# A change to a kernel

A Trainium2 kernel in Tile. Each change is traced through the code before it is run; then its result is given, and at the end why.

## The inputs

From the reference program:

~~~python
D_MODEL = 1024
BATCH = 1
SEQ = 256
DEPTH = 1
DEC_BATCH = 1
DEC_SEQ = 256
PAST_LEN = 128
N_META = 16
SSM_HEADS = 16
SSM_HEAD_DIM = 64
D_SSM = SSM_HEADS * SSM_HEAD_DIM
SSM_GROUPS = 2
HEADS_PER_GROUP = SSM_HEADS // SSM_GROUPS
D_STATE = 128
D_CONV = 5
D_CONV_CH = D_SSM + 2 * SSM_GROUPS * D_STATE
CHUNK = 128
META_PAD = CHUNK - N_META
MLA_HEADS = 8
QK_NOPE_DIM = 64
QK_ROPE_DIM = 32
V_HEAD_DIM = 64
Q_LORA_RANK = 384
KV_LORA_RANK = 256
D_ATTN = MLA_HEADS * V_HEAD_DIM
ROPE_THETA = 10000.0
Q_BLOCK = 128
D_MIX = D_SSM + D_ATTN
SPLIT_Z = D_SSM
SPLIT_XBC = SPLIT_Z + D_CONV_CH
SPLIT_DT = SPLIT_XBC + 2 * SSM_HEADS
SPLIT_CQ = SPLIT_DT + Q_LORA_RANK
SPLIT_CKV = SPLIT_CQ + KV_LORA_RANK
D_IN_PROJ = SPLIT_CKV + QK_ROPE_DIM
PEER_HEADS = 8
N_KEYS = 128
N_EXPERTS = N_KEYS * N_KEYS
PEER_TOPK = 16
D_KEY = 256
D_SUBKEY = D_KEY // 2
PEER_BLOCK = 256
DEEPNORM_ALPHA = (2.0 * DEPTH) ** 0.25
DEEPNORM_BETA = (8.0 * DEPTH) ** -0.25
EPS = 1e-5
~~~

The reference program's inputs, by name, type and shape:

~~~text
x_prompt: float32 [1, 256, 1024]
x_sample: float32 [1, 256, 1024]
meta_tokens: float32 [16, 1024]
ln_in_g: float32 [1024]
ln_in_b: float32 [1024]
w_in: float32 [1, 1024, 3264]
conv_w: float32 [1, 5, 1536]
conv_b: float32 [1, 1536]
dt_bias_fwd: float32 [1, 16]
dt_bias_bwd: float32 [1, 16]
a_log_fwd: float32 [1, 16]
a_log_bwd: float32 [1, 16]
d_skip: float32 [1, 16]
ssm_norm_g: float32 [1, 1024]
q_norm_g: float32 [1, 384]
w_uq: float32 [1, 384, 768]
kv_norm_g: float32 [1, 256]
w_ukv: float32 [1, 256, 1024]
attn_norm_g: float32 [1, 512]
w_out: float32 [1, 1536, 1024]
ln1_g: float32 [1, 1024]
ln1_b: float32 [1, 1024]
peer_w_query: float32 [1, 1024, 2048]
peer_sub_keys: float32 [1, 2, 8, 128, 128]
peer_u: float32 [1, 16384, 1024]
peer_v: float32 [1, 16384, 1024]
ln2_g: float32 [1, 1024]
ln2_b: float32 [1, 1024]
~~~

## The kernel

This version passes the check below. Parts that the changes do not touch are left out, as marked.

~~~python
import itertools
import math
from contextlib import ExitStack
import concourse.bass as bass
import concourse.tile as tile
from concourse import mybir
F32 = mybir.dt.float32
F32R = mybir.dt.float32r
I32 = mybir.dt.int32
F16 = mybir.dt.float16
U32 = mybir.dt.uint32
AF = mybir.ActivationFunctionType
OP = mybir.AluOpType
AX = mybir.AxisListType
PSUM = bass.MemoryType.PSUM
D = 1024
NM = 16
L = 272
T = 256
HS = 16
HA = 8
KEYS = 128
EPS = 1e-5
ALPHA = 2.0 ** 0.25
NCAND = 80
BIG = -3.0e38
GT = 0
ND = 384
GSC = 2.0 ** 14
GBB = 2
RES = 2
SPILL = 8
SP0 = 1
UPR = 2
RAWS = 3
GROWS = 5
NL = 4
VB, WHB = 2, 4
WARM, WARM_LN = 2, 2
GS = 0
TC = {"schedule_with_timeline_sim": True}
GDOWN, GUP, GLATE = 1.0, 2.0, 1.25
FIN = 116
EROWS, MRATE = 4, 0.8
HP = 400
RM, RS2, RM3, RS3, Q0 = 0.6, 0.6, 1.0, 0.7, 13
BANKS = (((3, 4, 5, 6), (), (0, 1, 2), (), (7,)), ((3, 4, 5), (6, 7), (0, 1, 2), (), (0, 1, 2)),
         ((3, 4, 5), (6, 7), (), (0, 1), (2,)), ((3, 4, 5), (6, 7), (0, 1), (), (2,)),
         ((3, 4), (6, 7), (2, 5), (0, 1), ()), ((3, 4, 5), (6, 7), (0, 1, 2), (), ()))
DEL = (3, 2)
SSA, SSM, SSX, SSY = "pd", "p", "p", "p"
WBUF = (3, 2)
ARAW = 3
# ... lines 54 to 56 left out
TILES = ((0, 16), (16, 128), (144, 128))
def build(ctx, tc, i, o):
    nc = tc.nc
    const = ctx.enter_context(tc.tile_pool(name="const", bufs=1))
    small = ctx.enter_context(tc.tile_pool(name="small", bufs=2))
    dram = ctx.enter_context(tc.tile_pool(name="dram", bufs=1, space=bass.MemoryType.DRAM))
    blk = ctx.enter_context(tc.tile_pool(name="blk", bufs=1))
    def pool(name, bufs, side="left", space=None):
        kw = {"space": space} if space is not None else {"side": side}
        return tc.tile_pool(name=name, bufs=bufs, reuse_waits="tile", **kw)
    def bcast_row(ap, n):
        return bass.AP(tensor=ap.tensor, offset=ap.offset, ap=[[0, 128], [1, n]])
    def cload(name, shape, src, eng=None):
        t = const.tile(shape, F32, name=name)
        (eng or nc.sync).dma_start(t, src)
        return t
# ... lines 73 to 75 left out
    sst = ExitStack()
    wst = ctx.enter_context(pool("wst", 1, "right"))
# ... lines 78 to 91 left out
    def ln_load(t):
        x = lnp.tile([128, D], F32, name="xin")
        nc.sync.dma_start(x, i[f"x{t // 2}"][(t % 2) * 128:(t % 2 + 1) * 128])
        return x
    eps = const.tile([128, 1], F32, name="eps")
    nc.vector.memset(eps, EPS)
    warm = small.tile([128, 1], F32, name="warm")
    nc.scalar.activation(warm, eps, AF.Sqrt)
    xin0.append(ln_load(0))
    xm = lnp.tile([128, 128], F32, name="xm", bufs=1)
    nc.scalar.dma_start(xm, i["meta"].rearrange("t (s d) -> (t s) d", s=8))
    for n, v in (("g", "ln_in_g"), ("b", "ln_in_b")):
        lnc["m" + n] = lnp.tile([128, 128], F32, name="m" + v, bufs=1)
# ... lines 105 to 108 left out
    for n, v in (("g", "ln_in_g"), ("b", "ln_in_b")):
        lnc[n] = lnp.tile([128, D], F32, name=v, bufs=1)
# ... lines 111 to 117 left out
    rope = ph.tile([128, L], F32, name="rope")
    nc.gpsimd.dma_start(rope, i["rope"])
    ones = const.tile([128, 128], F32, name="ones")
    nc.vector.memset(ones, 1.0)
    hd = [dram.tile([128, D], F32, name=f"hd{t}") for t in range(4)]
    zd = [dram.tile([128, D], F32, name=f"zd{t}") for t in range(4)]
    x1d = [dram.tile([128, D], F32, name=f"x1d{t}") for t in range(4)]
    gd = dram.tile([16, 128, ND // 16, 128], F32, name="gd")
    turn = {}
    def eng(phase, pattern):
        n = turn[phase] = turn.get(phase, -1) + 1
        return {"d": nc.vector, "p": nc.gpsimd}[pattern[n % len(pattern)]]
    def stream(src, n, lo_eng, own=None):
        p, x, nr, nb, W = own or (wst, "w", *WBUF, 1024)
        raw = p.tile([128, W], F32, name=x + "raw", bufs=nr)
        nc.sync.dma_start(raw[:, :n], src)
        hi = p.tile([128, W], F32R, name=x + "hi", bufs=nb)
        lo = p.tile([128, W], F32R, name=x + "lo", bufs=nb)
        nc.scalar.copy(hi[:, :n], raw[:, :n])
        lo_eng.tensor_tensor(lo[:, :n], raw[:, :n], hi[:, :n], op=OP.subtract)
        return hi[:, :n], lo[:, :n]
    raws = itertools.cycle(("wraw", "whi", "wraw", "wlo", "wraw", "whi", "wlo"))
    def whole(src, n, own=None):
        p, x, nr, W = own or (wst, None, None, 1024)
        name = next(raws) if own is None else x
        raw = p.tile([128, W], F32, name=name, bufs=nr or WBUF[name != "wraw"])
        nc.sync.dma_start(raw[:, :n], src)
        return raw[:, :n]
    def mm1(out, parts, n_done=0, n_all=None):
        n_all = n_all or len(parts)
        for n, (a, b) in enumerate(parts, n_done):
            nc.tensor.matmul(out, a, b, start=(n == 0), stop=(n == n_all - 1))
    def mm3(out, parts, n_done=0, n_all=None):
        n_all = n_all or 3 * len(parts)
        n = n_done
        for ah, al, bh, bl in parts:
            for a, b in ((ah, bh), (ah, bl), (al, bh)):
                nc.tensor.matmul(out, a, b, start=(n == 0), stop=(n == n_all - 1))
                n += 1
    def newton(out, w, P, n):
        v, t, y = (w[:P, q, :n] for q in range(3))
        nc.vector.tensor_single_scalar(t.bitcast(I32), v.bitcast(I32), 1, op=OP.logical_shift_right)
        nc.vector.tensor_scalar(y.bitcast(I32), t.bitcast(I32), -1.0, float(0x5F3759DF), op0=OP.mult, op1=OP.add)
        for it in range(3):
            if n == 1:
                nc.vector.scalar_tensor_tensor(t, y, v, y, op0=OP.mult, op1=OP.mult)
            else:
                nc.vector.tensor_tensor(t, y, v, op=OP.mult)
                nc.vector.tensor_tensor(t, t, y, op=OP.mult)
            nc.vector.tensor_scalar(t, t, -0.5, 1.5, op0=OP.mult, op1=OP.add)
            nc.vector.tensor_tensor(out if it == 2 else y, y, t, op=OP.mult)
    def rstd_of(out, ms, P, scale, n=1):
        w = small.tile([128, 3, 2], F32, name="nr")
        nc.vector.tensor_scalar(w[:P, 0, :n], ms, scale, EPS, op0=OP.mult, op1=OP.add)
        newton(out, w, P, n)
    def rstd_act(out, var, P):
        nc.scalar.activation(out, var, AF.Sqrt, bias=eps[:P], scale=1.0)
        nc.vector.reciprocal(out, out)
    def ln_stats(x, act=False):
        st = small.tile([128, 2, 6], F32, name="ln_st")
        mv = small.tile([128, 2], F32, name="ln_mv")
        rs = small.tile([128, 1], F32, name="ln_rs", bufs=4)
        P = 128
# ... lines 181 to 187 left out
        return mv, rs
    def layer_norm(dst, x, P, g, b, stats=None):
        mv, rs = stats or ln_stats(x)
        for c in range(2):
            cl = slice(c * 512, (c + 1) * 512)
            nc.vector.scalar_tensor_tensor(dst[:P, cl], x[:P, cl], mv[:P, 0:1], g[:P, cl], op0=OP.subtract, op1=OP.mult)
            nc.vector.scalar_tensor_tensor(dst[:P, cl], dst[:P, cl], rs[:P], b[:P, cl], op0=OP.mult, op1=OP.add)
    def transpose_split(pt, src, P, k0, dsts):
        for j in range(4):
            nc.tensor.transpose(pt[:, j, :P], src[:P, (k0 + j) * 128:(k0 + j + 1) * 128], ident[:P, :P])
        for hi, lo in dsts:
            nc.scalar.copy(hi, pt[:, :, :P])
            nc.vector.tensor_tensor(lo, pt[:, :, :P], hi, op=OP.subtract)
    def transpose_all(pt, src, k0, dst):
        for j in range(4):
            nc.tensor.transpose(pt[:, j], src[:, (k0 + j) * 128:(k0 + j + 1) * 128], ident)
        nc.scalar.copy(dst, pt)
    def transpose_gain(pt, src, k0, dst, g):
        for j in range(4):
            nc.tensor.transpose(pt[:, j], src[:, (k0 + j) * 128:(k0 + j + 1) * 128], ident)
        nc.vector.tensor_tensor(dst, pt, g.to_broadcast([128, 4, 128]), op=OP.mult)
    def blk_tile(shape):
        return blk.tile(shape, F32, name="blk", bufs=4)
    xbc = [blk_tile([128, 12, L])]
    yn = [blk_tile([128, 12, T])]
    misc = [ph.tile([128, L], F32, name="misc0")]
    pp = ctx.enter_context(pool("pp", 1, space=PSUM))
    def banks(*ns):
        it = itertools.cycle(ns)
        return lambda: pp.tile([128, 512], F32, name=f"bank{next(it)}")
    pu_bank = banks(0, 1)
    sets, held = {}, {}
    def phase(n):
        for k, b in enumerate(BANKS[n]):
            if b != held.get(k):
                held[k] = b
                sets[k] = banks(*b)
    def pm():
        return sets[2]()
    def at():
        return sets[0]()
    def sa():
        return sets[1]()
    def wa():
        return sets[3]()
    def mp():
        return sets[4]()
    phase(0)
    def quad(p):
        return p.rearrange("p (a b) -> p a b", a=4)
    hT = [(q.tile([128, 8, L], F32R, name=f"hT{s}"), blk.tile([128, 8, L], F32R, name="blk", bufs=4))
          for s, q in ((0, pha), (1, phb))]
    cqkv = {}
    def ln_meta():
        st = small.tile([128, 6], F32, name="lm_st")
        mv = small.tile([128, 4], F32, name="lm_mv")
        nc.vector.bn_stats(st, xm)
        nc.vector.bn_aggr(mv[:, 0:2], st)
        pt = at()
# ... lines 247 to 251 left out
        rs = small.tile([128, 1], F32, name="ln_rs", bufs=4)
# ... lines 253 to 255 left out
        pt = at()
        nc.tensor.transpose(pt[:, :128], xm, ident)
        for hi, lo in hT:
# ... lines 259 to 261 left out
    def ln_in(ts):
# ... lines 263 to 271 left out
        for t in ts:
            h = lnp.tile([128, D], F32, name="hln")
# ... lines 274 to 280 left out
    KT = ((0, 96), (96, 96), (192, 80))
    sc = 1.0 / math.sqrt(96.0)
    AOWN = (mw, "araw", ARAW, 512)
    def mla(s):
        for _ in range(DEL[s]):
            yield 1
        cn, rs = cqkv[s]
        dg = mw.tile([96, 96], F32, name="dg", bufs=1)
# ... lines 289 to 292 left out
        Rk = mw.tile([64, L], F32, name="sq", bufs=1)
        nc.scalar.copy(Rk, pR[:64, :L])
        scr = small.tile([128, 2], F32, name="scr")
        nc.vector.tensor_scalar(scr, rs[:, 0:2], sc, None, op0=OP.mult)
        kT = md.tile([128, HA, L], F32, name="kT")
        V = md.tile([96, 3, 512], F32, name="V")
# ... lines 299 to 319 left out
        ob = [mw.tile([128, 512], F32, name="ob") for _ in range(2)]
        for h in range(HA):
# ... lines 322 to 324 left out
            qT = mw.tile([128, T], F32, name="qT")
            nc.scalar.copy(qT[0:64], pq[0:64, :T])
            nc.vector.tensor_tensor(qT[64:128], pq[64:128, :T], rope[64:128, NM:], op=OP.mult)
            for t in range(2):
                ps = at()
                nc.tensor.matmul(ps[:, :L], qT[:, t * 128:(t + 1) * 128], kT[:, h], start=True, stop=True)
                mx = small.tile([128, 2], F32, name="mx")
                nc.vector.tensor_reduce(mx[:, 0:1], ps[:, :L], axis=AX.X, op=OP.max)
                nc.vector.tensor_scalar(mx[:, 0:1], mx[:, 0:1], scr[:, t:t + 1], -1.0, op0=OP.mult, op1=OP.mult)
                Pm = mw.tile([128, 288], F32, name="Pm")
# ... lines 335 to 339 left out
                PT = mw.tile([96, 3, 128], F32, name="PT")
                nc.scalar.copy(PT, p2[:96, :384].rearrange("p (a b) -> p a b", a=3))
                rv = small.tile([128, 1], F32, name="rv")
# ... lines 343 to 348 left out
        r = small.tile([128, 2], F32, name="mlr")
        for t in range(2):
            jk = mw.tile([128, 512], F16, name="sq", bufs=1)
# ... lines 352 to 357 left out
    def gate(s, c):
# ... lines 359 to 362 left out
        for t in range(2):
# ... lines 364 to 366 left out
            th = phw.tile([128, L], F32, name="th", bufs=2)[:, :256]
            nc.scalar.activation(th, pz, AF.Tanh, scale=0.5)
            zt = phw.tile([128, L], F32, name="cv")[:, :256]
# ... lines 370 to 372 left out
    def win(s):
        H, Lo = hT[s]
        for u in (W1 if s else W0):
# ... lines 376 to 381 left out
            if u < 12:
                cv = phw.tile([128, L], F32, name="cv")
# ... lines 384 to 389 left out
                th = phw.tile([128, L], F32, name="th", bufs=2)
# ... lines 391 to 394 left out
            else:
                k = u - 13
                if k == 0:
                    cqkv[s] = ph.tile([128, 5, L], F32, name="cn"), small.tile([128, 5], F32, name="rs")
# ... lines 399 to 402 left out
                sq = phw.tile([128, L], F32, name="sq", bufs=3)
# ... lines 404 to 413 left out
                if k == 4:
                    w = small.tile([128, 3, 5], F32, name="nrq")
# ... lines 416 to 420 left out
    def step(gen, n=1):
        for _ in range(n):
            if next(gen, None) is None:
                return False
        return True
    def mix(main, *others):
        acc = [0.0] * len(others)
        n = 0
        for _ in main:
            for q, (g, rate) in enumerate(others):
                acc[q] += rate
                while acc[q] >= 1.0:
                    acc[q] -= 1.0
                    step(g)
    ss_p = []
    ssp, sse = {}, {}
    def ssd_prep(s):
        pb_ = sa if s else at
        def tmp():
            if s:
                return ss_p[1].tile([128, 512], F32, name="A2", bufs=1)
            return phw.tile([128, L], F32, name="cv")
        dt = sp.tile([128, 3, 32], F32, name="dt")
        dA = sp.tile([128, 3, 32], F32, name="dA")
        nc.gpsimd.memset(dt, 0.0)
        pt = pb_()
# ... lines 447 to 475 left out
        rd = dram.tile([HS, 512], F32, name=f"rd{s}")
# ... lines 477 to 486 left out
        cs = sp.tile([128, 8, 32], F32, name="cs")
        ex = sp.tile([128, 8, 32], F32, name="ex")
# ... lines 489 to 494 left out
        ex0 = sp.tile([NM, 2, 32], F32, name="ex0")
        nc.scalar.activation(ex0, pc0[:NM, :64].rearrange("p (a b) -> p a b", a=2), AF.Exp)
        xw = sp.tile([128, 4, HS], F32, name="xw")
# ... lines 498 to 502 left out
    def ssd(s):
        sd, sw = ss_p
        X = xbc[s]
# ... lines 506 to 508 left out
        yg = [sd.tile([128, D], F32, name=f"y{j}") for j in range(2)]
        ss = small.tile([128, 2, 2], F32, name="ss")
        for g in range(2):
            Bt, Ct = X[:, 8 + g], X[:, 10 + g]
            raw, mf, mb = [], {}, {}
            for j, (c0, P) in enumerate(TILES):
                pb = sa()
                nc.tensor.matmul(pb[:P, :256], Bt[:, c0:c0 + P], Ct[:, NM:], start=True, stop=True)
                r = sw.tile([128, 256], F32, name=f"cb{j}", bufs=1)
                nc.scalar.copy(r[:P], pb[:P, :256])
                raw.append(r)
                if j:
                    dcol = slice((j - 1) * 128, j * 128)
                    mf[j] = sw.tile([128, 128], F32, name=f"mf{j}", bufs=1)
                    mb[j] = sw.tile([128, 128], F32, name=f"mb{j}", bufs=1)
# ... lines 524 to 526 left out
            for j, (c0, P) in enumerate(TILES):
# ... lines 528 to 530 left out
                xx = sw.tile([128, 512], F32, name=f"xt{j}", bufs=1)
# ... lines 532 to 534 left out
            def scaled(j, w):
                P = TILES[j][1]
                t = sw.tile([128, 512], F32, name="xs_s")
                eng("ssx", SSX).tensor_tensor(t[:P].rearrange("p (h d) -> p h d", h=8),
                                        xt[j][:P].rearrange("p (h d) -> p h d", h=8),
                                        w[:P, hs, None].to_broadcast([P, 8, 64]), op=OP.mult)
                return t
            for j in (1, 2):
                dcol = slice((j - 1) * 128, j * 128)
                pd = sa()
                for q in range(2):
                    R = sw.tile([128, 4, 2, 128], F32, name="R", bufs=1)
                    nc.sync.dma_start(R, bass.AP(tensor=rd.tensor,
                                                 offset=rd.offset + (g * 8 + q * 4) * 512 + (j - 1) * 128,
                                                 ap=[[0, 128], [256, 8], [1, 128]]))
                    A = sw.tile([128, 4, 128], F32, name="A")
                    A2 = quad(sw.tile([128, 512], F32, name="A2", bufs=1))
                    Dm = sw.tile([128, 4, 128], F32, name="Dm")
                    for hh in range(4):
                        h = g * 8 + q * 4 + hh
                        cf = cs[:, (j - 1) * 4, h:h + 1]
                        cb = cs[:, (j - 1) * 4 + 1, HS + h:HS + h + 1]
                        nc.scalar.activation(A[:, hh], R[:, hh, 0], AF.Relu, bias=cf, scale=-1.0)
                        nc.vector.tensor_scalar(A2[:, hh], R[:, hh, 1], cb, 0.0, op0=OP.subtract, op1=OP.max)
                        nc.scalar.activation(Dm[:, hh], mf[j], AF.Copy, scale=dt[:, j, h:h + 1])
                        nc.vector.scalar_tensor_tensor(Dm[:, hh], mb[j], dt[:, j, HS + h:HS + h + 1], Dm[:, hh],
                                                       op0=OP.mult, op1=OP.add)
                    eng("ssa", SSA).tensor_tensor(A, A, A2, op=OP.add)
                    nc.scalar.activation(A, A, AF.Exp, scale=-1.0)
                    eng("ssm", SSM).tensor_tensor(A, A, Dm, op=OP.mult)
                    for hh in range(4):
                        sl = slice((q * 4 + hh) * 64, (q * 4 + hh + 1) * 64)
                        nc.tensor.matmul(pd[:, sl], A[:, hh], xt[j][:, sl], start=True, stop=True)
                    yield 1
                pf = sa()
                x0 = scaled(0, xw[:, j - 1])
                nc.tensor.matmul(pf, raw[0][:NM, dcol], x0[:NM], start=True, stop=(j == 1))
                if j == 2:
                    x1 = scaled(1, xw[:, 2])
                    nc.tensor.matmul(pf, raw[1][:, dcol], x1, start=False, stop=True)
                y = yg[j - 1][:, g * 512:(g + 1) * 512]
                yv = y.rearrange("p (h d) -> p h d", h=8)
                t2 = sw.tile([128, 512], F32, name="t2")
# ... lines 578 to 584 left out
                if j == 1:
                    pb2 = sa()
                    x2 = scaled(2, xw[:, 3])
                    nc.tensor.matmul(pb2, raw[2][:, dcol], x2, start=True, stop=True)
                    t3 = sw.tile([128, 512], F32, name="t2")
                    nc.vector.tensor_tensor(t3.rearrange("p (h d) -> p h d", h=8),
# ... lines 591 to 594 left out
                zt = sw.tile([128, 512], F32, name="t2")
                nc.sync.dma_start(zt, zd[2 * s + j - 1][:, g * 512:(g + 1) * 512])
                nc.vector.scalar_tensor_tensor(y, y, 0.5, zt, op0=OP.mult, op1=OP.mult)
                nc.scalar.activation(zt, y, AF.Square, accum_out=ss[:, j - 1, g:g + 1])
                yield 1
        sse[s] = yg, ss
    def ssd_end(s):
        yg, ss = sse.pop(s)
        r = small.tile([128, 2], F32, name="ssr")
        nc.vector.tensor_tensor(r, ss[:, :, 0], ss[:, :, 1], op=OP.add)
        rstd_of(r, r, 128, 1.0 / D, 2)
        for k0 in (0, 4):
            for j in range(2):
                ysl = yg[j][:, k0 * 128:(k0 + 4) * 128]
                if j:
                    nc.vector.tensor_scalar(ysl, ysl, r[:, j:j + 1], None, op0=OP.mult)
                else:
                    nc.scalar.activation(ysl, ysl, AF.Copy, scale=r[:, j:j + 1])
                transpose_gain(quad(sa()), yg[j], k0, yn[s][:, k0:k0 + 4, j * 128:(j + 1) * 128], gssm[:, k0:k0 + 4, None])
    lq = {}
    KK = (8, 9, 10, 11, 0, 1, 2, 3, 4, 5, 6, 7)
    class Wout:
        def __init__(self, s, bank, tbank):
            self.s, self.bank, self.tbank, self.xf, self.lows = s, bank, tbank, None, []
        def prod(self, acc, t, n, w):
            k = KK[n]
            mm1(acc, [(yn[self.s][:, k, t * 128:(t + 1) * 128], w[:, (k % 2) * 512:(k % 2 + 1) * 512])], n_done=n, n_all=12)
        def weight(self, c, n):
            return whole(i["w_out"][c, KK[n] // 2], 1024)
        def rows(self):
            h = self.h = blk_tile([128, 3, D])
            for t in range(2):
                nc.sync.dma_start(h[:, t], hd[2 * self.s + t])
            nc.scalar.dma_start(h[:, 2], bcast_row(i["ln1_g"], D))
            if self.s == 0:
                lq["b"] = gp.tile([128, D], F32, name="x1g")
                nc.scalar.dma_start(lq["b"], bcast_row(i["ln1_b"], D))
        def first(self):
            self.acc = [self.bank() for t in range(2)]
            for n in range(0, 12, 2):
                w = self.weight(0, n)
                for t in range(2):
                    self.prod(self.acc[t], t, n, w)
                    self.prod(self.acc[t], t, n + 1, w)
                yield 1
        def add(self, t, c):
            x = self.h[:, t, c * 512:(c + 1) * 512]
            nc.vector.scalar_tensor_tensor(x, x, ALPHA, self.acc[t], op0=OP.mult, op1=OP.add)
        def load2(self):
            self.ws = [self.weight(1, n) for n in range(0, 12, 2)]
        def second(self, t):
            self.acc[t] = self.bank()
            for n in range(12):
                self.prod(self.acc[t], t, n, self.ws[n // 2])
                if n % 4 == 3:
                    yield 1
        def norm(self, t):
            x = self.h[:, t]
            layer_norm(x, x, 128, self.h[:, 2], lq["b"], ln_stats(x, True) if self.s else None)
            (nc.gpsimd if self.s else nc.sync).dma_start(x1d[2 * self.s + t], x)
        def turn(self, t):
            s = self.s
            xf = self.xf = lq[f"x{s}"] = self.xf or blk_tile([128, 8, T])
            c0 = (2 * s + t - 1) * 128
            lows = self.lows
            for k0 in (0, 4):
                pt = quad(self.tbank())
                for j in range(4):
                    nc.tensor.transpose(pt[:, j], self.h[:, t, (k0 + j) * 128:(k0 + j + 1) * 128], ident)
                nc.scalar.copy(xf[:, k0:k0 + 4, t * 128:(t + 1) * 128], pt)
                if s:
                    hi, lo = (x[:, k0:k0 + 4, c0:c0 + 128] for x in (x1T_hi, x1T_lo))
                    nc.scalar.copy(hi, pt)
                    lows.append((lo, pt, hi))
    def wout(s):
        o = Wout(s, wa, at)
        yield from o.first()
        o.rows()
        with tc.high_priority(offset=HP):
            for t in range(2):
                o.add(t, 0)
        o.load2()
        for t in range(2):
            yield from o.second(t)
            with tc.high_priority(offset=HP):
                o.add(t, 1)
                o.norm(t)
                o.turn(t)
            yield 1
    def top16(t, hh, S):
        v, ix = tv[t][:, hh], ti[t][:, hh]
        nc.vector.max(v[:, 0:8], S)
        nc.vector.max_index(ix[:, 0:8], v[:, 0:8], S)
        S2 = rt2.tile([128, 128], F32, name="S2")
        nc.vector.match_replace(S2, v[:, 0:8], S, BIG)
        nc.vector.max(v[:, 8:16], S2)
        nc.vector.max_index(ix[:, 8:16], v[:, 8:16], S2)
    def queries(s, n):
        for hh in range(n):
            key = rt2.tile([128, 128], F32, name="key")
            nc.sync.dma_start(key, i["keysT"][:, hh])
            w = whole(i["w_q"][hh], 1024).rearrange("p (k m) -> p k m", k=8)
            pq = pm()[:, :T]
            mm1(pq, [(w[:, k], lq[f"x{s}"][:, k]) for k in range(8)])
            qs = rt2.tile([128, T], F32, name="qs")
            nc.scalar.copy(qs, pq)
            psc = quad(at())
            for t in range(2):
                nc.tensor.matmul(psc[:, t], qs[:, t * 128:(t + 1) * 128], key, start=True, stop=True)
            for t in range(2):
                top16(2 * s + t, hh, psc[:, t])
            yield 1
    qk, qw, qq = {}, {}, {}
    def qload(hh):
        if hh < 16:
            qk[hh] = qp.tile([128, 128], F32, name="qkey", bufs=3)
            nc.sync.dma_start(qk[hh], i["keysT"][:, hh])
            qw[hh] = whole(i["w_q"][hh], 1024, (qp, "qraw", 3, 1024)).rearrange("p (k m) -> p k m", k=8)
    def qproj(s, hh):
        if hh < 16:
            pq = qbank()[:, :T]
            w = qw.pop(hh)
            mm1(pq, [(w[:, k], lq[f"x{s}"][:, k]) for k in range(8)])
            qq[hh] = rt2.tile([128, T], F32, name="qs")
            nc.scalar.copy(qq[hh], pq)
    def qtop(s, hh):
        psc, qs, key = quad(pbank()), qq.pop(hh), qk.pop(hh)
        for t in range(2):
            nc.tensor.matmul(psc[:, t], qs[:, t * 128:(t + 1) * 128], key, start=True, stop=True)
        for t in range(2):
            top16(2 * s + t, hh, psc[:, t])
    slots, bank, stg1, stgd = {}, {"f": sa}, [], []
    def route(t):
        V = nc.vector
        v = tv[t].rearrange("p (h a) k -> p h a k", a=2)
        cand = rp.tile([128, 8, NCAND], F32, name="cand")
# ... lines 731 to 736 left out
        tops = rp.tile([128, 8, 16], F32, name="tops")
        topp = rp.tile([128, 8, 16], U32, name="topp")
        tf = rp.tile([128, 2, 128, 2], F16, name="tf")
        tix = ti[t].rearrange("p (h a) k -> p h a k", a=2)
        for half in range(2):
            nc.scalar.copy(tf[:, half].rearrange("p (h k) b -> p h k b", h=8),
                           tix[:, :, half, :, None].to_broadcast([128, 8, 16, 2]))
        for h in range(8):
            V.max(tops[:, h, 0:8], cand[:, h])
            V.max_index(topp[:, h, 0:8], tops[:, h, 0:8], cand[:, h])
            c2 = rp.tile([128, NCAND], F32, name="c2")
# ... lines 748 to 752 left out
        sh = cand.rearrange("p h c -> p (h c)")[:, 128:256].rearrange("p (h k) -> p h k", h=8)
        V.tensor_tensor(sh, tops, tops[:, :, 0:1].to_broadcast([128, 8, 16]), op=OP.subtract)
        nc.scalar.activation(sh, sh, AF.Exp)
        q2 = cand.rearrange("p h c -> p (h c)")[:, :128].rearrange("p (h k) -> p h k", h=8).bitcast(U32)
        nc.gpsimd.memset(q2, 1)
        yield 1
        w = rp.tile([128, 4, 8, 16], U32, name="dec")
        ab = rp.tile([128, 2, 8, 16], F16, name="ab")
# ... lines 761 to 766 left out
        V.tensor_tensor(x, q, x, op=OP.logical_shift_left)
        V.tensor_tensor(ab[:, 1], r, x, op=OP.subtract)
        V.tensor_tensor(x, q2, grp, op=OP.logical_shift_left)
        V.tensor_single_scalar(x, x, 1, op=OP.logical_shift_right)
        V.tensor_tensor(ab[:, 0], x, q, op=OP.add)
        sm = small.tile([128, 8], F32, name="sm")
        V.tensor_reduce(sm, sh, axis=AX.X, op=OP.add)
        V.reciprocal(sm, sm)
        ij = rp.tile([128, 3, 128], F32, name="ij")
        gate = ggate if t == GT else ij[:, 2]
        V.tensor_tensor(gate.rearrange("p (h k) -> p h k", h=8), sh,
                        sm[:, :, None].to_broadcast([128, 8, 16]), op=OP.mult)
# ... lines 779 to 781 left out
        for half in range(2):
            eq = rp.tile([128, 8, 16, 16], F16, name="lq")
# ... lines 784 to 796 left out
        def turn():
            for q in range(3):
                nc.tensor.transpose(pT[:, q], ij[:, q], ident)
        late.append(turn)
        yield 1
        ijT = rp.tile([128, 4, 128, 2], F16, name="ijT", bufs=2)
        nc.vector.tensor_copy(ijT[:, 0:3], pT[:, 0:3, :, None].to_broadcast([128, 3, 128, 2]))
        nc.vector.tensor_tensor(ijT[:, 3], pT[:, 2, :, None].to_broadcast([128, 128, 2]), ijT[:, 2], op=OP.subtract)
        slots[t] = ijT
        yield 1
    def gunits(t):
        stg = {}
        def unit(b, hb):
            oh = []
            def hot():
                c = b * 16 + hb * 8
                iot = iotaR.rearrange("p (a b) -> p a b", b=2)[:, None].to_broadcast([128, 8, 64, 2])
                oh.extend(gb.tile([128, 8, 128], F16, name=n) for n in ("ohb", "oha", "ohg"))
                vb, va, vg = (x.rearrange("p e (a b) -> p e a b", b=2) for x in oh)
                it, jt, g0, g1 = (slots[t][:, x, c:c + 8, None, :].to_broadcast([128, 8, 64, 2]) for x in range(4))
                nc.vector.tensor_tensor(vb, iot, jt, op=OP.is_equal)
                nc.vector.tensor_tensor(va, iot, it, op=OP.is_equal)
                nc.vector.tensor_tensor(vg, va, g0, op=OP.mult)
                nc.vector.tensor_tensor(va, va, g1, op=OP.mult)
            def fill():
                ohb, oha, ohg = oh
                if hb == 0:
                    stg[b] = stg1[0].tile([128, 128, 16], F32, name="stg", bufs=2)
                for q4 in range(2):
                    pg = quad(bank["f"]())
                    for q in range(4):
                        e = q4 * 4 + q
                        nc.tensor.matmul(pg[:, q], ohb[:, e], ohg[:, e], start=True, stop=False)
                        nc.tensor.matmul(pg[:, q], ohb[:, e], oha[:, e], start=False, stop=True)
                    e0 = hb * 8 + q4 * 4
                    nc.scalar.activation(stg[b][:, :, e0:e0 + 4], pg.rearrange("p q i -> p i q"), AF.Copy,
# ... lines 833 to 838 left out
    for _ in ln_in((0, 1)):
# ... lines 840 to 842 left out
    for n in range(WARM_LN):
        nc.tensor.matmul(pw, ident, xin0[1][:, :512], start=True, stop=True)
    lnb = ln_in((2, 3))
    w0 = win(0)
    for n in range(6):
        step(w0)
        if n == 0:
            dtb, aneg, dskip = (sp.tile([128, n], F32, name=f"head{q}") for q, n in enumerate((32, 32, HS)))
            for t, v, n_ in ((dtb, "dt_bias", 32), (aneg, "a_log", 32), (dskip, "d_skip", HS)):
                nc.sync.dma_start(t, bcast_row(i[v], n_))
            notTI = sp.tile([128, 128], F32, name="notTI")
            notTE = sp.tile([128, 128], F32, name="notTE")
            nc.gpsimd.tensor_scalar(notTI, TI, -1.0, 1.0, op0=OP.mult, op1=OP.add)
            nc.gpsimd.tensor_scalar(notTE, TE, -1.0, 1.0, op0=OP.mult, op1=OP.add)
            nc.scalar.activation(aneg, aneg, AF.Exp)
            nc.vector.tensor_scalar(aneg, aneg, -1.0, None, op0=OP.mult)
# ... lines 859 to 869 left out
    step(lnb, 10)
    ln.close()
    phase(1)
    ss_p.extend((sst.enter_context(pool("sd", 1)), sst.enter_context(pool("sw", 2))))
    misc.append(ss_p[0].tile([128, L], F32, name="misc1"))
    xbc.append(blk_tile([128, 12, L]))
    w1, sd0, mla1 = win(1), ssd(0), mla(1)
    mix(w1, (sd0, RS), (mla1, RM1))
    step(sd0, 100)
    ssd_end(0)
    s1b.close()
    yn.append(blk_tile([128, 12, T]))
    phase(2)
    tv = [rt1.tile([128, 16, 16], F32, name=f"tv{t}") for t in range(4)]
    ti = [rt1.tile([128, 16, 16], U32, name=f"ti{t}") for t in range(4)]
    sd1 = ssd(1)
    mix(wout(0), (mla1, RM), (sd1, RS2))
    phase(3)
    mix(queries(0, Q0), (mla1, RM3), (sd1, RS3))
    step(mla1, 100)
    step(sd1, 100)
    s1.close()
    phase(4)
    xt_pool = ctx.enter_context(pool("x1Tp", 1, "right"))
    x1T_hi = xt_pool.tile([128, 8, ND], F32R, name="x1T_hi")
    x1T_lo = xt_pool.tile([128, 8, ND], F32R, name="x1T_lo")
    rt = ExitStack()
    rp = rt.enter_context(pool("rp", 1, "right"))
    er = rt.enter_context(pool("er", 1, "right"))
    eidx = gp.tile([128, 128], I32, name="eidx")
    ggate = gp.tile([128, 128], F32, name="ggate")
    act = gp.tile([128, 128], F32, name="act")
    iotaA = rp.tile([128, 16, 16], F16, name="iotaA")
    nc.gpsimd.iota(iotaA, pattern=[[1, 16], [0, 16]], base=0, channel_multiplier=0, allow_small_or_imprecise_dtypes=True)
    x1_1 = lq["x0"][:, :, 128:256]
    nc.scalar.copy(x1T_hi[:, :, 0:128], x1_1)
    nc.vector.tensor_tensor(x1T_lo[:, :, 0:128], x1_1, x1T_hi[:, :, 0:128], op=OP.subtract)
    def chain(*parts):
        for f, t in parts:
            for _ in f(t):
                yield 1
    rows = {}
    def gather(n):
        if n < 256:
            p, nb = (dw[0], GROWS) if dw else (er, EROWS)
            rows[n] = p.tile([128, D], F32, name="grow", bufs=nb)
            nc.gpsimd.indirect_dma_start(out=rows[n], out_offset=None, in_=i["uv"[n // 128]],
                                         in_offset=bass.IndirectOffsetOnAxis(ap=eidx[:, n % 128:n % 128 + 1], axis=0))
    nxt = [0]
    def ask():
        while nxt[0] < 256 and len(rows) < (GROWS if dw else EROWS) and not hold:
            gather(nxt[0])
            nxt[0] += 1
    def gathered():
        for n in range(256):
# ... lines 925 to 929 left out
            if n < 128:
                nc.vector.scalar_tensor_tensor(r, r, 1.0, x1g, op0=OP.mult, op1=OP.mult, accum_out=act[:, k:k + 1])
            else:
                nc.vector.scalar_tensor_tensor(x1g, r, act[:, k:k + 1], x1g, op0=OP.mult, op1=OP.add)
            if n == 127:
# ... lines 935 to 941 left out
    hdr = {g: dram.tile([128, 8 * ND], F32, name=f"hdr{g}") for g in range(RES, RES + SPILL)}
    def reload(g):
        hblk[g] = blk_tile([128, 8, ND])
        nc.sync.dma_start(hblk[g].rearrange("p c t -> p (c t)"), hdr[g])
    acc = []
    ur, uw, vr, vw = {}, {}, {}, {}
    def uload(c):
        if c < 128:
            ur[c] = wst.tile([128, 1024], F32, name="wraw", bufs=WBUF[0])
            nc.sync.dma_start(ur[c], i["uT"][c])
    def up_tile(c, name):
        if ahead[0] == 2 and c % 3 == 2:
            return qp.tile([128, 1024], F32R, name=f"x{name}", bufs=1)
        return wst.tile([128, 1024], F32R, name=name, bufs=WBUF[1])
    def uhigh(c):
        if c < 128:
            hi = up_tile(c, "whi")
            nc.scalar.copy(hi, ur[c])
            uw[c] = [hi]
    def ulow(c):
        if c < 128:
            lo = up_tile(c, "wlo")
            nc.vector.tensor_tensor(lo, ur.pop(c), uw[c][0], op=OP.subtract)
            uw[c].append(lo)
    def usplit(c):
        uhigh(c)
        ulow(c)
    def umul(c):
        hi, lo = (x.rearrange("p (k m) -> p k m", k=8) for x in uw.pop(c))
        pu = pu_bank()[:, :ND]
        mm3(pu, [(hi[:, k], lo[:, k], x1T_hi[:, k, :ND], x1T_lo[:, k, :ND]) for k in range(8)])
        if c % 8 == 0:
            hblk[c // 8] = blk_tile([128, 8, ND])
        def evict():
            nc.scalar.activation(hblk[c // 8][:, c % 8], pu, AF.Gelu)
            if c % 8 == 7 and c // 8 in hdr:
                nc.scalar.dma_start(hdr[c // 8], hblk[c // 8].rearrange("p c t -> p (c t)"))
        return evict
    def gload(g, q=None):
        if g < 16:
            gblk[g] = stgd[0].tile([128, ND // 16, 8, 16], F32, name="stg", bufs=2)
            (q or nc.sync).dma_start(gblk[g].rearrange("p b i t -> p (b i t)"), gd[g].rearrange("p b x -> p (b x)"))
    def vload(c):
        if c < 128:
            vr[c] = dw[0].tile([128, D], F32, name="vraw", bufs=RAWS)
            nc.sync.dma_start(vr[c], i["v"][c * 128:(c + 1) * 128])
    def vsplit(c):
        if c >= 128:
            return
        raw = vr.pop(c)
        if c < 126:
            hi, lo = (dw[0].tile([128, D], F32R, name=n, bufs=VB) for n in ("vhi", "vlo"))
        else:
            hi, lo = (wst.tile([128, D], F32R, name=n, bufs=WBUF[1]) for n in ("whi", "wlo"))
        w = dw[0].tile([128, ND], F32, name="w")
        wh = dw[0].tile([128, ND], F32R, name="wh", bufs=WHB)
        wl = dw[0].tile([128, ND], F32R, name="wl", bufs=WHB)
        nc.scalar.copy(hi, raw)
        nc.vector.tensor_tensor(w.rearrange("p (b t) -> p b t", t=16),
                                hblk[c // 8][:, c % 8].rearrange("p (b t) -> p b t", t=16),
                                gblk[c // 8][:, :, c % 8], op=OP.mult)
        nc.scalar.copy(wh, w)
        nc.vector.tensor_tensor(lo, raw, hi, op=OP.subtract)
        nc.vector.tensor_tensor(wl, w, wh, op=OP.subtract)
        vw[c] = wh, wl, hi, lo
    def outer(c, t, wh, wl, hi, lo, qs=(0, 1)):
        tl = slice(t * 128, (t + 1) * 128)
        for q in qs:
            ql = slice(q * 512, (q + 1) * 512)
            mm3(acc[2 * t + q], [(wh[:, tl], wl[:, tl], hi[:, ql], lo[:, ql])], n_done=3 * c, n_all=384)
    def finish(t, h, ops=()):
        T_ = t + 1 if ops else GT
        st = small.tile([128, 2, 6], F32, name="ln_st")
        mv = small.tile([128, 2], F32, name="ln_mv")
        rs = small.tile([128, 1], F32, name="ln_rs", bufs=4)
        cls = [slice(c * 512, (c + 1) * 512) for c in range(2)]
        for c in range(2):
            for n, k in enumerate(ops, 124):
                outer(n, t, *vw[k], qs=(c,))
            if ops:
                nc.vector.scalar_tensor_tensor(h[:, cls[c]], h[:, cls[c]], ALPHA, acc[2 * t + c], op0=OP.mult, op1=OP.add)
            nc.vector.bn_stats(st[:, c], h[:, cls[c]])
        nc.vector.bn_aggr(mv, st)
        rstd_act(rs, mv[:, 1:2], 128)
        if T_ < 2 and ops:
            nm = small.tile([128, 1], F32, name="ln_nm")
            nc.vector.tensor_scalar(nm, mv[:, 0:1], rs, -1.0, op0=OP.mult, op1=OP.mult)
        for c in range(2):
            x = h[:, cls[c]]
            if c == 1 and T_ < 2 and ops:
                nc.scalar.activation(x, x, AF.Identity, bias=nm, scale=rs)
                nc.gpsimd.tensor_tensor(x, x, gb2[:, 0, cls[c]], op=OP.mult)
                nc.gpsimd.tensor_tensor(x, x, gb2[:, 1, cls[c]], op=OP.add)
            else:
                nc.vector.scalar_tensor_tensor(x, x, mv[:, 0:1], gb2[:, 0, cls[c]], op0=OP.subtract, op1=OP.mult)
                nc.vector.scalar_tensor_tensor(x, x, rs, gb2[:, 1, cls[c]], op0=OP.mult, op1=OP.add)
            ((nc.sync, nc.scalar)[c] if ops else nc.gpsimd).dma_start(o[f"y{T_ // 2}"][(T_ % 2) * 128:(T_ % 2 + 1) * 128, cls[c]], x)
    def pace(x):
        pace.acc += x
        while pace.acc >= 1.0:
            pace.acc -= 1.0
            step(gg)
    pace.acc = 0.0
    phase(5)
    stx = ExitStack()
    cu, n_up = 0, 8 * (RES + SPILL)
    qbank, pbank = banks(2, 3), banks(4, 5)
# ... lines 1049 to 1051 left out
    def upto(q, n, f):
        while nl[q] <= n:
            f(nl[q])
            nl[q] += 1
    def unit(u, rate, is_up=True, first=False):
        nonlocal cu
        hot, fill = u
        c = cu if is_up and cu < n_up else None
        if c is not None:
            cu += 1
            upto(0, c + ahead[0] + 1, uload)
            upto(1, c + ahead[0], uhigh)
        if not first:
            hot()
        if c is not None:
            umul(c)()
        while late:
            late.pop()()
        if c is not None:
            upto(2, c + ahead[0], ulow)
        if first:
            hot()
        if fill:
            late.append(fill)
        pace(rate)
    def rsteps(t):
        g = route(t)
        return [(lambda: step(g), None) for _ in range(6 if t == GT else 7)]
    wide = banks(2, 3, 4, 5, 6, 7)
    def merge(a, b):
        out, k = [], 0
        for n, u in enumerate(a):
            while k < len(b) and k * len(a) <= n * len(b):
                out.append(b[k])
                k += 1
            out.append(u)
        return out + b[k:]
    with tc.manual_schedule():
        wo = Wout(1, banks(0, 1, 2, 3), banks(4, 5, 6, 7))
        wo.rows()
        f = wo.first()
        step(f, 2)
        ssd_end(1)
        step(f, 100)
        sst.close()
        stg1.append(stx.enter_context(pool("stg1", 1)))
        gb = rt.enter_context(pool("gb", GBB, "right"))
        qp = rt.enter_context(pool("qp", 1, "right"))
        iotaR = gb.tile([128, 128], F16, name="iotaR", bufs=1)
        nc.gpsimd.iota(iotaR, pattern=[[1, 128]], base=0, channel_multiplier=0, allow_small_or_imprecise_dtypes=True)
        wo.load2()
        for h in range(Q0, 16):
            qload(h)
        for t in range(2):
            wo.add(t, 0)
        for t in range(2):
            for _ in wo.second(t):
                pass
        qbank, pbank = banks(0, 1), banks(2, 3)
        for t in range(2):
            wo.add(t, 1)
            wo.norm(t)
        upto(0, 2, uload)
        qproj(0, Q0)
        wo.turn(0)
        qproj(0, Q0 + 1)
        wo.turn(1)
        for lo, pt, hi in wo.lows:
            nc.vector.tensor_tensor(lo, pt, hi, op=OP.subtract)
        qtop(0, Q0)
        qproj(0, Q0 + 2)
        qload(0)
        qload(1)
        qtop(0, Q0 + 1)
        x1g = gp.tile([128, D], F32, name="x1g")
        nc.sync.dma_start(x1g, x1d[GT])
        upto(1, 0, uhigh)
        upto(2, 0, ulow)
        qbank, pbank = banks(2, 3), banks(4, 5)
        qproj(1, 0)
        qtop(0, Q0 + 2)
        upto(1, 1, uhigh)
        upto(2, 1, ulow)
        g1 = gunits(1)
        for h, u in enumerate(rsteps(1) + rsteps(GT) + g1[:3]):
            qload(h + 2)
            qtop(1, h)
            qproj(1, h + 1)
            unit(u, 0.0, first=u[1] is None)
        us = merge(g1[3:], rsteps(2)) + merge(gunits(2), rsteps(3)) + gunits(3)
        for n, u in enumerate(us):
            bank["f"] = wide
            if n == len(us) - 4:
                ahead[0] = 1
            unit(u, 0.0 if u[1] is None else MRATE, first=u[1] is None)
        while late:
            late.pop()()
        hold.append(1)
        while rows:
            step(gg)
        rt.close()
        stx.close()
        rtl.close()
        dw.append(ctx.enter_context(pool("dw", 2, "right")))
        stgd.append(ctx.enter_context(pool("stgd", 1)))
        acc.extend(banks(n)() for n in range(2, 8))
        nop = (lambda: None, None)
        unit(nop, 0.0)
        gload(0, nc.gpsimd)
        for n in range(2):
            unit(nop, 0.0)
# ... lines 1163 to 1167 left out
        for c in range(128 - NL):
            if c % 8 == 2:
                gload(c // 8 + 1)
            if c % 8 == 4 and c // 8 + 2 in hdr:
                reload(c // 8 + 2)
            if c == 1:
# ... lines 1174 to 1177 left out
            if 2 < c < FIN + 4:
                pace(GDOWN if c < 104 else GLATE)
            elif c == FIN + 4:
                step(gg, 1000)
# ... lines 1182 to 1192 left out
            if c == FIN:
# ... lines 1194 to 1199 left out
                warm2 = small.tile([128, 1], F32, name="warm")
# ... lines 1201 to 1248 left out
def kernel(**inputs):
# ... lines 1250 to 1254 left out
    ins = {k: nc.dram_tensor(f"in_{k}", v.shape, mybir.dt.from_np(v.dtype), kind="ExternalInput").ap()
           for k, v in arrays.items()}
    outs = {f"y{s}": nc.dram_tensor(f"out_y{s}", (T, D), F32, kind="ExternalOutput").ap() for s in range(2)}
# ... lines 1258 to 1263 left out
~~~

## The check

Each version is built for the chip and then run in the instruction-level simulator with its race detector on. The run must end, and the outputs must be finite and agree with the reference within bounds. A version can fail by a data race, a semaphore race, a deadlock, NaN or inf, wrong values, a read of memory that it has not written, or a refusal by the build. The simulator fills memory that was never written with NaN and refuses most reads of bytes that still belong to an earlier tile. Tile gives a tile its slot at its first write; tiles of one tag take their slots in the order in which the code first writes them, while other ready work may be reordered; a deadlock over slots is found when the kernel is built.

## Change 1, to the kernel above

~~~diff
--- before.py
+++ after.py
@@ -616,11 +616,34 @@
     class Wout:
         def __init__(self, s, bank, tbank):
             self.s, self.bank, self.tbank, self.xf, self.lows = s, bank, tbank, None, []
+        def halves(self, p):
+            y = yn[self.s]
+            self.yh = p.tile([128, 8, T], F32R, name="yh")
+            self.yl = p.tile([128, 8, T], F32R, name="yl")
+            for k0 in (0, 4):
+                for t in range(2):
+                    sl = (slice(None), slice(k0, k0 + 4), slice(t * 128, (t + 1) * 128))
+                    nc.scalar.copy(self.yh[sl], y[sl])
+                    nc.vector.tensor_tensor(self.yl[sl], y[sl], self.yh[sl], op=OP.subtract)
         def prod(self, acc, t, n, w):
             k = KK[n]
-            mm1(acc, [(yn[self.s][:, k, t * 128:(t + 1) * 128], w[:, (k % 2) * 512:(k % 2 + 1) * 512])], n_done=n, n_all=12)
-        def weight(self, c, n):
-            return whole(i["w_out"][c, KK[n] // 2], 1024)
+            sl, wl = slice(t * 128, (t + 1) * 128), slice((k % 2) * 512, (k % 2 + 1) * 512)
+            if self.s == 0 or n < 4:
+                mm1(acc, [(yn[self.s][:, k, sl], w[:, wl])], n_done=n, n_all=28 if self.s else 12)
+            else:
+                mm3(acc, [(self.yh[:, k, sl], self.yl[:, k, sl], w[0][:, wl], w[1][:, wl])], n_done=3 * n - 8, n_all=28)
+        def weight(self, c, n, p=None):
+            src = i["w_out"][c, KK[n] // 2]
+            if self.s == 0 or n < 4:
+                return whole(src, 1024, p and (wst, ("whi", "wlo")[n // 2], WBUF[1], 1024))
+            if p is None:
+                return stream(src, 1024, nc.vector)
+            raw = wst.tile([128, 1024], F32, name="wraw", bufs=WBUF[0])
+            nc.sync.dma_start(raw, src)
+            hi, lo = (p.tile([128, 1024], F32R, name=f"wo{x}{n}") for x in ("hi", "lo"))
+            nc.scalar.copy(hi, raw)
+            nc.vector.tensor_tensor(lo, raw, hi, op=OP.subtract)
+            return hi, lo
         def rows(self):
             h = self.h = blk_tile([128, 3, D])
             for t in range(2):
@@ -640,8 +663,8 @@
         def add(self, t, c):
             x = self.h[:, t, c * 512:(c + 1) * 512]
             nc.vector.scalar_tensor_tensor(x, x, ALPHA, self.acc[t], op0=OP.mult, op1=OP.add)
-        def load2(self):
-            self.ws = [self.weight(1, n) for n in range(0, 12, 2)]
+        def load2(self, p=None):
+            self.ws = [self.weight(1, n, p) for n in range(0, 12, 2)]
         def second(self, t):
             self.acc[t] = self.bank()
             for n in range(12):
@@ -654,7 +677,10 @@
             (nc.gpsimd if self.s else nc.sync).dma_start(x1d[2 * self.s + t], x)
         def turn(self, t):
             s = self.s
-            xf = self.xf = lq[f"x{s}"] = self.xf or blk_tile([128, 8, T])
+            if self.xf is None:
+                self.xf = [blk.tile([128, 8, T], F32 if s else F32R, name="blk", bufs=4) for _ in range(2 - s)]
+                lq[f"x{s}"] = self.xf[0] if s else self.xf
+            xf = self.xf[0]
             c0 = (2 * s + t - 1) * 128
             lows = self.lows
             for k0 in (0, 4):
@@ -666,6 +692,9 @@
                     hi, lo = (x[:, k0:k0 + 4, c0:c0 + 128] for x in (x1T_hi, x1T_lo))
                     nc.scalar.copy(hi, pt)
                     lows.append((lo, pt, hi))
+                else:
+                    hi, lo = (x[:, k0:k0 + 4, t * 128:(t + 1) * 128] for x in self.xf)
+                    nc.vector.tensor_tensor(lo, pt, hi, op=OP.subtract)
     def wout(s):
         o = Wout(s, wa, at)
         yield from o.first()
@@ -693,9 +722,10 @@
         for hh in range(n):
             key = rt2.tile([128, 128], F32, name="key")
             nc.sync.dma_start(key, i["keysT"][:, hh])
-            w = whole(i["w_q"][hh], 1024).rearrange("p (k m) -> p k m", k=8)
+            wh, wl = (x.rearrange("p (k m) -> p k m", k=8) for x in stream(i["w_q"][hh], 1024, nc.vector))
+            xh, xl = lq[f"x{s}"]
             pq = pm()[:, :T]
-            mm1(pq, [(w[:, k], lq[f"x{s}"][:, k]) for k in range(8)])
+            mm3(pq, [(wh[:, k], wl[:, k], xh[:, k], xl[:, k]) for k in range(8)])
             qs = rt2.tile([128, T], F32, name="qs")
             nc.scalar.copy(qs, pq)
             psc = quad(at())
@@ -710,11 +740,22 @@
             qk[hh] = qp.tile([128, 128], F32, name="qkey", bufs=3)
             nc.sync.dma_start(qk[hh], i["keysT"][:, hh])
             qw[hh] = whole(i["w_q"][hh], 1024, (qp, "qraw", 3, 1024)).rearrange("p (k m) -> p k m", k=8)
+    def qhalf(hh):
+        raw = qw[hh]
+        hi, lo = (wst.tile([128, 1024], F32R, name=f"w{x}", bufs=WBUF[1]).rearrange("p (k m) -> p k m", k=8)
+                  for x in ("hi", "lo"))
+        nc.scalar.copy(hi, raw)
+        nc.vector.tensor_tensor(lo, raw, hi, op=OP.subtract)
+        qw[hh] = hi, lo
     def qproj(s, hh):
         if hh < 16:
             pq = qbank()[:, :T]
             w = qw.pop(hh)
-            mm1(pq, [(w[:, k], lq[f"x{s}"][:, k]) for k in range(8)])
+            x = lq[f"x{s}"]
+            if s:
+                mm1(pq, [(w[:, k], x[:, k]) for k in range(8)])
+            else:
+                mm3(pq, [(w[0][:, k], w[1][:, k], x[0][:, k], x[1][:, k]) for k in range(8)])
             qq[hh] = rt2.tile([128, T], F32, name="qs")
             nc.scalar.copy(qq[hh], pq)
     def qtop(s, hh):
@@ -895,15 +936,13 @@
     x1T_lo = xt_pool.tile([128, 8, ND], F32R, name="x1T_lo")
     rt = ExitStack()
     rp = rt.enter_context(pool("rp", 1, "right"))
-    er = rt.enter_context(pool("er", 1, "right"))
     eidx = gp.tile([128, 128], I32, name="eidx")
     ggate = gp.tile([128, 128], F32, name="ggate")
     act = gp.tile([128, 128], F32, name="act")
     iotaA = rp.tile([128, 16, 16], F16, name="iotaA")
     nc.gpsimd.iota(iotaA, pattern=[[1, 16], [0, 16]], base=0, channel_multiplier=0, allow_small_or_imprecise_dtypes=True)
-    x1_1 = lq["x0"][:, :, 128:256]
-    nc.scalar.copy(x1T_hi[:, :, 0:128], x1_1)
-    nc.vector.tensor_tensor(x1T_lo[:, :, 0:128], x1_1, x1T_hi[:, :, 0:128], op=OP.subtract)
+    for dst, src in zip((x1T_hi, x1T_lo), lq["x0"]):
+        nc.scalar.copy(dst[:, :, 0:128], src[:, :, 128:256])
     def chain(*parts):
         for f, t in parts:
             for _ in f(t):
@@ -951,7 +990,7 @@
             nc.sync.dma_start(ur[c], i["uT"][c])
     def up_tile(c, name):
         if ahead[0] == 2 and c % 3 == 2:
-            return qp.tile([128, 1024], F32R, name=f"x{name}", bufs=1)
+            return ux.tile([128, 1024], F32R, name=f"x{name}", bufs=1)
         return wst.tile([128, 1024], F32R, name=name, bufs=WBUF[1])
     def uhigh(c):
         if c < 128:
@@ -1092,25 +1131,34 @@
         f = wo.first()
         step(f, 2)
         ssd_end(1)
+        sst.close()
+        wos = ExitStack()
+        wop = wos.enter_context(pool("wop", 1))
+        qp = rt.enter_context(pool("qp", 1, "right"))
+        wo.halves(wop)
         step(f, 100)
-        sst.close()
-        stg1.append(stx.enter_context(pool("stg1", 1)))
-        gb = rt.enter_context(pool("gb", GBB, "right"))
-        qp = rt.enter_context(pool("qp", 1, "right"))
-        iotaR = gb.tile([128, 128], F16, name="iotaR", bufs=1)
-        nc.gpsimd.iota(iotaR, pattern=[[1, 128]], base=0, channel_multiplier=0, allow_small_or_imprecise_dtypes=True)
-        wo.load2()
+        wo.load2(wop)
         for h in range(Q0, 16):
             qload(h)
         for t in range(2):
             wo.add(t, 0)
+        qhalf(Q0)
         for t in range(2):
             for _ in wo.second(t):
                 pass
+        wos.close()
+        stg1.append(stx.enter_context(pool("stg1", 1)))
+        er = rt.enter_context(pool("er", 1, "right"))
+        gb = rt.enter_context(pool("gb", GBB, "right"))
+        ux = rt.enter_context(pool("ux", 1, "right"))
+        iotaR = gb.tile([128, 128], F16, name="iotaR", bufs=1)
+        nc.gpsimd.iota(iotaR, pattern=[[1, 128]], base=0, channel_multiplier=0, allow_small_or_imprecise_dtypes=True)
         qbank, pbank = banks(0, 1), banks(2, 3)
         for t in range(2):
             wo.add(t, 1)
             wo.norm(t)
+            if t == 0:
+                qhalf(Q0 + 1)
         upto(0, 2, uload)
         qproj(0, Q0)
         wo.turn(0)
@@ -1119,6 +1167,7 @@
         for lo, pt, hi in wo.lows:
             nc.vector.tensor_tensor(lo, pt, hi, op=OP.subtract)
         qtop(0, Q0)
+        qhalf(Q0 + 2)
         qproj(0, Q0 + 2)
         qload(0)
         qload(1)
~~~

### Trace

1. The hunks in order.
 - `Wout.halves`: new tiles `yh`, `yl` [128,8,256] F32R, 8192 B each.
 - `prod`: for s=1 and n>=4, three F32R products; group length 28.
 - `weight`: `stream`, or `wraw` plus `wohi{n}`/`wolo{n}` in pool `p`; for n<4 with `p`, tags `whi`/`wlo`.
 - `load2(p)`: passes the pool on.
 - `turn`: s=0 gets two F32R `blk` tiles; an added DVE subtract.
 - `queries`, `qproj`: F32R triples for s=0; new `qhalf` on `whi`/`wlo`.
 - `x1T_hi/lo` are copied from the two halves.
 - `er` opens later; `up_tile` uses `ux`.
 - The manual section: `sst.close()` earlier, `wop` opened and closed, `qp` earlier, `stg1`/`er`/`gb`/`ux` after `second`.

2. Does the accumulation count close? n=0..3 gives positions 0..3, `start` only at 0. n=4 gives 3*4-8=4, covering 4,5,6; n=5 starts at 7; n=11 starts at 25, covering 25,26,27, and `n_all - 1` is 27. There is exactly one start and one stop. For s=0, `n_all` stays 12. Each acc owns its bank, so no other start clears its bits.

3. Indices. `KK[4..11]` is 0..7, inside the 8 of `yh`. `halves` loops k0 in (0,4) and t in (0,1), covering all 8x256. It reads `yn[1][:,0:8]`, which `ssd_end(1)` writes just before through `transpose_gain`. n<4 uses k=8..11 from `yn` itself, `w` being one AP. In `second`, `self.ws[n // 2]` gives APs for n=0..3 and pairs for n=4..11; `first` passes the same w to n and n+1. Types match each branch.

4. Are the operands legal? `yh`, `wohi`, `xf` hi are written by `nc.scalar.copy` into F32R, and the lows by DVE into F32R, as `umul`'s operands are. Output widths are 512 and 256 fp32, within one bank. The added `turn` subtract has one PSUM input (`pt`) and one SBUF input (`hi`); the Trainium skill allows VectorE at most one tensor input from PSUM. F32 and F32R matmuls share an accumulation group, but PSUM accumulates fp32 and the flags go by element, so this is sound.

5. `blk` has four slots, and s=0 now asks for one more. First-write order: the two `hT` lows, `xbc0`, `yn0`, `xbc1`, h0, xf0 hi, xf0 lo. At `turn(0)` the live tiles are `xbc1` (ssd(1) still runs), `yn0` (second(1) still reads it), h0, and xf0 hi. Four slots are taken, so can xf0 lo ever be written?
 It needs `yn0` or another to be released. `yn0` is released after the matmuls of second(1). Those need `ws` (already requested), `yn0`, and a `wa` bank. BANKS[2] gives `wa` banks 0,1 and `at` banks 3,4,5. The two `pt` tiles waiting for the lo subtract hold `at` banks only. Second(1)'s bank comes free through `add(1,0)`, coded earlier. So PE finishes second(1), `yn0` is released, and lo gets its slot. This part is outside `manual_schedule`, so ready work may pass the blocked DVE subtract. mla(1) may stall on `at` meanwhile, but second(1) does not need it. No cycle.

6. `blk` afterwards. Before the manual section ssd(1) ends (`step(sd1, 100)`), releasing `xbc1`; h0 is released after turn(1). Then xf0 hi, xf0 lo, h1 (`wo.rows()`) and `yn1` make four. `hblk[0]` first comes in a `unit`, after `qproj(0, Q0 + 2)`, the last printed reader of both xf0 halves; h1 also ends at turn(1). In program order every release precedes its need.

7. `whi`/`wlo`, two slots each, in manual order.
 `raws` has supplied 12 names in wout(0), so if only printed callers advance it, first's n=0,2 take index 5 `whi`, index 6 `wlo`. Any other phase also rotates whole loads whose readers come next. Then streams n=4,6,8,10 each rotate with their readers following.
 load2 takes one `whi` (n=0) and one `wlo` (n=2), held until second(1). `qhalf(13)` takes the other of each, displacing stream n=10, already read. `qhalf(14)` comes after both `second` loops and takes the ws slots. `qhalf(15)` displaces 13, read by `qproj(0, Q0)` earlier. `uhigh(0)` displaces 14, read by the second `qproj`; `uhigh(1)` displaces 15, read by the third. All close.

8. `wraw`, three slots: load2 uses four, each consumed by its own copy and subtract before the next loop pass. The DMA for n=10 waits for n=4's readers, which precede on ACT and DVE. `uload` 0..2 then find them released. wout(0)'s six held weights are any six of the seven-name cycle, at most 3/2/2.

9. `qp`: `qraw` has three slots: 13,14,15, then `qload(0)` follows `qhalf(15)`, and every raw is read only by its `qhalf` for s=0. `qkey`: `qload(1)` waits for `qtop(0, Q0+1)`, coded just after. That qtop needs key 14 and `qq[14]`, both produced earlier, nothing behind that DMA on SP; the wait ends.

10. Space. Under `wop`: 2x8192 + 8x4096 = 49152, plus `qp` 1536+12288=13824: 62976 B. The earlier layout at this point held `stg1` 16384, `er` 16384, `gb` 12544, `qp` 22016: 67328 B. After `wos.close()` the sum is again 67328 (`ux` takes 8192 from `qp`). Growth is absent. The right side closes as `ux`, `gb`, `er`, `qp`, `rp` through `rt`; on the left `sst` closes before `wop`, and `wop` before `stg1`.

11. Moved names. `er` is first used in `gather`, reached through `pace` with a nonzero rate, after the first loop's 0.0 rates; `gathered` is partly left out. `sst.close()` now precedes first's n=4 onward, which reads only `wst` and `wop`; `yg` was last read in `ssd_end(1)`. `wop` bytes over `yg` have waits from Tile. `ux` is opened before the units reach c=2. `x1T_lo` receives F32R lows computed as `pt - hi`, the same quantity as before.

12. Accuracy. The dropped term is low times low. `umul` uses this split already, but queries now feed a top-16 choice, so near-ties could move. The split residue keeps the error near fp32 level, so a flip is unlikely.

13. No certain fault was found. The riskiest access is xf0 lo as the fifth `blk` tile; it closes because second(1) uses `wa` banks and releases `yn0`. Remaining doubt is that slot wait and the top-k precision. The forecast is a pass.

Verdict before the run: it passes the check (chance of passing: 80 in 100).

### Result

The version passed the check.

## Why change 1 passed

A near version deadlocked:

~~~text
DeadlockException: Deadlock detected!
Tile wraw_5330 (needed by I-5331, InstDMACopy from kernel.py::133) is waiting for a slot of tag 'wraw' (without tag= or offset=, a tile's tag is its name) of pool 'wst' (bufs=3); all of that tag's slots are held by wraw_5276, wraw_5294, wraw_5312.
Tile blk_5267 (needed by I-5269, InstTensorTensor from kernel.py::627) is waiting for a slot of tag 'blk' (without tag= or offset=, a tile's tag is its name) of pool 'blk' (bufs=4); all of that tag's slots are held by blk_3537, blk_3952, blk_3953, blk_5193.
[cut]
~~~

From that version to this one:

~~~diff
--- before.py
+++ after.py
@@ -620,5 +620,5 @@
             y = yn[self.s]
             self.yh = p.tile([128, 8, T], F32R, name="yh")
-            self.yl = blk.tile([128, 8, T], F32R, name="blk", bufs=4)
+            self.yl = p.tile([128, 8, T], F32R, name="yl")
             for k0 in (0, 4):
                 for t in range(2):
@@ -636,5 +636,5 @@
             src = i["w_out"][c, KK[n] // 2]
             if self.s == 0 or n < 4:
-                return whole(src, 1024, p and (p, f"wor{n}", 1, 1024))
+                return whole(src, 1024, p and (wst, ("whi", "wlo")[n // 2], WBUF[1], 1024))
             if p is None:
                 return stream(src, 1024, nc.vector)
@@ -1144,5 +1144,4 @@
             wo.add(t, 0)
         qhalf(Q0)
-        qhalf(Q0 + 1)
         for t in range(2):
             for _ in wo.second(t):
@@ -1159,4 +1158,6 @@
             wo.add(t, 1)
             wo.norm(t)
+            if t == 0:
+                qhalf(Q0 + 1)
         upto(0, 2, uload)
         qproj(0, Q0)
~~~

The tightest place is tag `blk`, four slots, inside `tc.manual_schedule()`. When `wo.halves(wop)` runs, four tiles are live: both `xf` halves of s=0, `h` from `wo.rows()`, and `yn[1]`. The line that keeps it right is `self.yl = p.tile([128, 8, T], F32R, name="yl")`, with `p` being `wop`.

The near version took `yl` from `blk` as a fifth tile. Its message shows `blk_5267`, needed by an `InstTensorTensor`, waiting on four holders. These are likely `yn[1]` (`blk_3537`), the two halves (`blk_3952`, `blk_3953`) and `h` (`blk_5193`). None can be released first: `yn[1]` is read until the `second` loops, `h` until `wo.turn(1)`, and the halves until `qproj(0, Q0 + 2)`. All of these come after `first`'s later matmuls, which read `yl`.

The `wraw` wait is likely a consequence. Three tiles are held, and the fourth is the `stream` load for n=10. The subtracts that would release them stand behind the `yl` subtract on VectorE.

The rule is that a tile takes its slot at its first write and keeps it until its last use; the check's text gives the first half, and the message shows slots still held by tiles with readers to come. The earlier fifth request, the low half in `turn` for s=0, differs: it is outside the manual section, and `second(1)` can finish and release `yn[0]`.

On a chip. No chip run of this version is shown, and a pass in the simulator leaves that open.

The trace in hindsight. The forecast was right. Step 6 decided it: it counted the two `xf` halves, `h` and `yn[1]` as exactly four `blk` tiles, and step 10 counted `yl` in `wop`. Step 13 ranked the low half in `turn` as riskiest; the near version broke at the same tag, but at `yl`.



Step 7 named the tags of n=0 and n=2 on the condition that only printed callers advance `raws`, and argued that any other phase closes too. Step 11 rested on `gathered`, partly left out. Step 12's view of near-ties was a judgement. The result settles the slot wait of step 5 and, for the tested inputs, the top-16 precision. The byte sums of step 10 recount to 62976 and 67328.

To carry over. When a change puts a new tile in a full tag within a manually ordered section, list the tiles live at its first write and check that one of them has its last reader before that write in the code, or on another engine and needing nothing behind that write, as `qtop(0, Q0+1)` in step 9.
